# A change to a kernel

A Trainium2 kernel in raw Bass. Each change is traced through the code before it is run; then its result is given, and at the end why.

## The inputs

From the reference program:

~~~python
D_MODEL = 1024
BATCH = 1
SEQ = 256
DEPTH = 2
N_A = DEPTH // 2
N_B = DEPTH - N_A
H_A = 16
NOPE_A = 64
ROPE_A = 32
V_A = 64
Q_LORA = 768
KV_LORA = 256
WIDTH_A = H_A * V_A
QBLOCK = 128
H_B = 16
HD_B = 64
WIDTH_B = H_B * HD_B
MOBA_BLOCK = 256
MOBA_TOPK = 3
QCHUNK = 8
THETA = 10000.0
LN_EPS = 1e-5
RMS_EPS = 1e-6
ALPHA = (2 * DEPTH) ** 0.25
BETA = (8 * DEPTH) ** (-0.25)
DEPTH_2 = 1
EPS = 1e-6
GRID_W = 64
D_MIX = D_MODEL
GLA_HEADS = 4
GLA_DK = 64
GLA_DV = 128
GLA_KEY_WIDTH = GLA_HEADS * GLA_DK
GLA_WIDTH = GLA_HEADS * GLA_DV
GLA_GATE_RANK = 16
GLA_GATE_NORM = 16.0
GLA_CHUNK = 64
ATT_HEADS = 8
ATT_KV_HEADS = 2
ATT_HEAD_DIM = 64
ATT_WIDTH = ATT_HEADS * ATT_HEAD_DIM
ATT_KV_WIDTH = ATT_KV_HEADS * ATT_HEAD_DIM
Q_BLOCK = 128
ROPE_THETA = 10000.0
N_GROUPS = 8
EXPERTS_PER_GROUP = 8
N_EXPERTS = N_GROUPS * EXPERTS_PER_GROUP
TOP_K = 2
D_EXPERT = 512
MOE_BLOCK = 128
D_IN = 2336
_drawn_inputs = setup_inputs
def setup_inputs(seed=0):
    out = dict(first_inputs(seed))
    for name, value in second_inputs(seed + 1).items():
        if name != "x":
            out[name + "_2"] = value
    return out
def setup_inputs(seed=0):
    import zlib
    import numpy as np
    out = dict(_drawn_inputs(seed))
    spreads = {}
    factors = {'mla_q_norm': 8.0,
     'mla_kv_norm': 8.0,
     'gla_up_fwd_bias_2': 3.324,
     'gla_up_bwd_bias_2': 2.951,
     'gla_out_gain_2': 6.815,
     'q_norm_gain_2': 3.028,
     'k_norm_gain_2': 4.171,
     'att_out_gain_2': 3.177,
     'norm2_gain_2': 2.891,
     'b_group_2': 6.954,
     'b_expert_2': 8.0,
     'final_gain_2': 2.834}
    for name, (base, spread) in spreads.items():
        noise = np.random.default_rng([zlib.crc32(name.encode()), seed]).standard_normal(out[name].shape)
        drawn = base * np.exp(spread * noise) if base else spread * noise
        out[name] = __import__('jax').numpy.asarray(drawn.astype(out[name].dtype))
    for name, factor in factors.items():
        out[name] = (out[name] * factor).astype(out[name].dtype)
    return out
~~~

## The kernel

This version passes the check below. Parts that the changes do not touch are left out, as marked.

~~~python
from contextlib import ExitStack
import numpy as np
import concourse.bass as bass
from concourse import mybir
ALU = mybir.AluOpType
ACT = mybir.ActivationFunctionType
AX = mybir.AxisListType
F32 = mybir.dt.float32
F32R = mybir.dt.float32r
BF16 = mybir.dt.bfloat16
I32 = mybir.dt.int32
P = 128
D = 1024
SEQ = 256
TILES = SEQ // P
KD = D // P
# ... lines 17 to 20 left out
HD = 64
# ... lines 22 to 25 left out
RMS_EPS = 1e-6
GH, GDK, GDV = 4, 64, 128
GW = GH * GDK
CHUNK = 64
NCHUNK = SEQ // CHUNK
QH, KVH = 8, 2
NG, EPG = 8, 8
NE = NG * EPG
FE = 512
SLOTS = 32
GROUP = 4
# ... lines 37 to 39 left out
RING = 6
FRONT = 4
FRONT_SLOT = (4, 0, 2, 3)
SLOT = 4096
LAG = 2
BLOCKS = (
# ... lines 46 to 70 left out
def block_of(job):
    name, b, _ = job
# ... lines 73 to 87 left out
GATE_TURNED_AT = {7: 0, 11: 1, 15: 2}
KV_ORDER = [(way, step) for step in range(SEQ // 64 - 1) for way in range(2)]
RSQRT = {}
_at = 0
# ... lines 92 to 98 stand in the diff
GAIN_N1, GAIN_MIX, GAIN_N2, GAIN_ROWS = 0, 8, 16, 24
def shape_constants():
    f = np.float32
    tok = np.arange(SEQ, dtype=f)
# ... lines 103 to 112 left out
    row, col = np.floor(tok / 64).astype(f), (tok % 64).astype(f)
# ... lines 114 to 118 left out
    src, dst = i[:, None], i[None, :]
# ... lines 120 to 138 left out
    at, out = 0, {}
# ... lines 140 to 143 left out
def build(nc, t):
    where, const_cols = const_layout()
    with ExitStack() as ctx:
        def sb(name, shape, dt=F32):
            return ctx.enter_context(nc.sbuf_tensor(name, shape, dt))
        def sem(name):
            return ctx.enter_context(nc.semaphore(name))
        bank = [ctx.enter_context(nc.psum_tensor(f"bank{i}", [P, 512], F32)) for i in range(8)]
# ... lines 152 to 164 left out
        ring = sb("ring", [P, RING, SLOT])
        ring_lo = shared("ring_lo", [P, RING, SLOT], ring_at)
        consts = sb("consts", [P, const_cols])
        res = sb("res", [P, TILES, D])
# ... lines 169 to 171 left out
        expert_area = nc.alloc_sbuf_tensor_at("expert_area", [P, KD * SEQ], F32, offset=xt_at)
        spare_at = aligned()
        spare = sb("spare", [P, 2, SLOT])
        def within_spare(name, shape, at, dt=F32):
# ... lines 176 to 187 left out
        wide = sb("wide", [P, TILES, D])
# ... lines 189 to 192 left out
        early_down = nc.alloc_sbuf_tensor_at("early_down", [P, SLOT], F32, offset=val_at)
# ... lines 194 to 206 left out
        small = sb("small", [P, 512])
# ... lines 208 to 211 left out
        rstd = sb("rstd", [P, RSQRT_COLS])
# ... lines 213 to 219 left out
        def const(name):
            a, n = where[name]
            return consts[:, a:a + n]
# ... lines 223 to 248 left out
        final_row = tmp[:, 1, :]
# ... lines 250 to 257 left out
        hidden_t = unused[:, 1024:1152]
# ... lines 259 to 261 left out
        top1, best1, top1_negative, top2, best2, ratio = (small[:, a:a + 2] for a in (168, 170, 172, 174, 176, 178))
        share, share1, share2 = (small[:, a:a + 2] for a in (180, 182, 184))
        logits = small[:, 0:2 * (NG + NE)].rearrange("p (t n) -> p t n", t=TILES)
        routing = tmp[:, 0, :].rearrange("p (t n) -> p t n", t=TILES)
        g_work, g_low = routing[:, :, 0:NG], routing[:, :, NG:2 * NG]
        work1, hot1, second, work2, chosen, part2 = (routing[:, :, a:a + NE] for a in (16, 80, 144, 208, 272, 336))
        q_scale = small[:, 192:194]
        logit_bank = bank[6:8]
        ranks_in = [bank[6][:, P:P + NE], bank[2][:, 0:NE]]
        counts_in = bank[3][:, 0:NE]
        routed = wide.rearrange("p t (c k) -> p t c k", c=KD)
        last_weighted = tmp[:, 0, 0:4 * P].rearrange("p (e t s) -> p e t s", e=2, t=TILES)
# ... lines 274 to 279 stand in the diff
        x_landed = [sem(f"x_landed{i}") for i in range(3)]
        warm_set = sem("warm_set")
        first_chunk_hi = sem("first_chunk_hi")
        first_chunk_split = sem("first_chunk_split")
# ... lines 284 to 291 left out
        row_landed = sem("row_landed")
# ... lines 293 to 354 left out
        first_gate_up_landed = [sem(f"first_gate_up_landed{i}") for i in range(GROUP)]
        first_down_landed = [sem(f"first_down_landed{i}") for i in range(GROUP)]
        first_part_used = sem("first_part_used")
        second_gate_up_landed = [sem(f"second_gate_up_landed{i}") for i in range(GROUP)]
        second_down_landed = [sem(f"second_down_landed{i}") for i in range(GROUP)]
# ... lines 360 to 368 left out
        hidden_ready = sem("hidden_ready")
        hidden_t_ready = sem("hidden_t_ready")
        down_in_psum = sem("down_in_psum")
# ... lines 372 to 383 stand in the diff
        res_kept = sem("res_kept")
        gates_ready = sem("gates_ready")
        act_chain = sem("act_chain")
        dve_chain = sem("dve_chain")
        out_ready = sem("out_ready")
        out_stored = sem("out_stored")
# ... lines 390 to 470 left out
        def _(sp):
            sp.dma_start(consts[:, 0:P], t["consts"][:, 0:P]).then_inc(ident_landed, 16)
            x_rows = t["x"].rearrange("b (t p) d -> p (b t) d", p=P)
            w_rows = t["mla_w_in"][0][:, 0:512].rearrange("(c p) n -> p c n", p=P)
            for i in range(4):
                if i < 3:
                    part = (slice(0, 256), slice(256, 512), slice(512, D))[i]
                    sp.dma_start(res[:, :, part], x_rows[:, :, part]).then_inc(x_landed[i], 16)
                sp.dma_start(quarter_of(i)[0].rearrange("p (c n) -> p c n", c=2),
                             w_rows[:, 2 * i:2 * i + 2, :]).then_inc(quarter_signal(i), 16)
            def load_small():
                for at, src in ((slice(0, Q_LORA), t["mla_q_norm"]), (slice(Q_LORA, D), t["mla_kv_norm"])):
                    sp.dma_start(latent_row[:, at], src.to_broadcast([P, src.shape[1]])).then_inc(latent_row_landed, 16)
                rows = ((GAIN_N1, t["norm1_gain_2"], 8),
# ... lines 485 to 490 left out
                for dst, src in ((router_b[:, 0:NG], t["b_group_2"]), (router_b[:, NG:], t["b_expert_2"]),
                                 (head_gain[:, 0:HD], t["q_norm_gain_2"]), (head_gain[:, HD:], t["k_norm_gain_2"])):
                    sp.dma_start(dst, src.to_broadcast([P, src.shape[1]])).then_inc(small_landed, 16)
                sp.dma_start(pick_gain[:], t["norm2_gain_2"][0].rearrange("(p c) -> p c", c=KD)).then_inc(
# ... lines 495 to 503 left out
            for b, (name, kc, first, n) in enumerate(BLOCKS):
# ... lines 505 to 510 left out
                dst = ring[:, slot_of(b), 0:kc * n].rearrange("p (c n) -> p c n", c=kc)
                sp.dma_start(dst, src).then_inc(block_landed[b % FRONT], 16)
                if b == 13:
                    load_router()
                if b == 2:
                    load_small()
                    sp.dma_start(consts[:, P:], t["consts"][:, P:]).then_inc(consts_landed, 16)
            def gate_or_up(name, e, dst, signal):
                src = t[name][0, bass.ds(e, 1)].rearrange("e (p c) f -> p (e c f)", c=KD)
                sp.dma_start(dst, src).then_inc(signal, 16)
            def down(e, dst, signal):
                src = t["w_down_2"][0, bass.ds(e, 1)].rearrange("e (p k) n -> p (e k n)", k=4)
                sp.dma_start(dst, src).then_inc(signal, 16)
# ... lines 524 to 533 left out
            def down_taken(count):
                return lambda: sp.wait_ge(down_in_psum, count)
            def load_further_experts(first, rounds, before=0):
                with sp.Fori(0, rounds) as r:
                    for i in range(GROUP):
                        taken = before + first + GROUP * r + (GROUP - 1 + i)
                        load_expert(GROUP * r + (first + GROUP + i), i % 2, hidden_taken(taken), down_taken(taken))
            def load_last_expert():
# ... lines 542 to 558 stand in the diff
                down(1, ring[:, 5, :], first_down_landed[1])
                projected("w_in_2", 4)
                gate_or_up("w_up_2", 0, ring[:, 1, :], first_gate_up_landed[0])
                down(0, ring[:, 2, :], first_down_landed[0])
                sp.wait_ge(decay_in_psum, 2)
                sp.wait_ge(gqa_ready, 2)
                gate_or_up("w_up_2", 3, spare[:, 1, :], first_gate_up_landed[3])
                sp.wait_ge(gla_intra, 2)
                down(2, early_down[:], first_down_landed[2])
                gate_or_up("w_up_2", 1, extra[:, 1, :], first_gate_up_landed[1])
# ... lines 569 to 588 left out
            for part in range(4):
# ... lines 590 to 594 left out
                for k, name in enumerate(("w_gate_2", "w_up_2")):
                    sp.dma_start(ring[:, k, at], t[name][0, 4].rearrange("(p c) f -> p (c f)", c=KD)[:, at]).then_inc(
# ... lines 597 to 617 left out
            for e in range(9, 3 * GROUP):
                load_expert(e, e % 2, hidden_taken(e - 1), down_taken(e - 1))
            load_further_experts(2 * GROUP, ROUNDS - 4)
            for i in range(GROUP - 1):
                e = NE - GROUP + i
                load_expert(e, i % 2, hidden_taken(e - 1), down_taken(e - 1))
            load_last_expert()
            sp.wait_ge(routing_ready, 1)
            most = sp.value_load(largest[0:1, 0:1], min_val=0, max_val=SEQ)
            with sp.If(most > SLOTS):
                with sp.Fori(1, PASSES) as p:
# ... lines 629 to 638 stand in the diff
            def scale_gla_heads(r, n):
                pool.wait_ge(rsqrt_done, n + 1)
                for tile in range(TILES):
                    o = wide[:, tile, 0:512]
# ... lines 643 to 656 left out
            def zero_other_heads():
                pool.wait_ge(proj_in_psum, JOB["moba_w_in", 0, 1] + 1)
                pairs = q_b.rearrange("p (c two) s -> p c two s", two=2)
                for odd in range(2):
                    rows = slice(HD * (1 - odd), HD * (2 - odd))
                    nc.gpsimd.memset(pairs[rows, :, odd, :], 0.0).then_inc(q_b_zeroed, 1)
# ... lines 663 to 673 left out
            for name, (n, a, w) in RSQRT.items():
# ... lines 675 to 679 left out
                nc.gpsimd.tensor_tensor(rstd[:, a:a + w], var[:, a:a + w], power[:, 0:w], ALU.pow).then_inc(
# ... lines 681 to 688 left out
        def _(act):
            def split_first(i):
                w, _, hi = quarter_of(i)
                act.wait_ge(quarter_signal(i), 16)
                if i == 0:
                    nc.scalar.copy(hi[:, 0:512], w[:, 0:512]).then_inc(first_chunk_hi, 1)
                    nc.scalar.copy(hi[:, 512:1024], w[:, 512:1024]).then_inc(hi_ready, 1)
                else:
                    nc.scalar.copy(hi, w).then_inc(hi_ready, 1)
            def split_second(i):
                w, _, hi = quarter_of(i, 1)
                act.wait_ge(second_quarter_signal(i), 16)
                nc.scalar.copy(hi, w).then_inc(hi_ready, 1)
            def turned_hi(i):
                act.wait_ge(tr_in_psum, i + 1)
                nc.scalar.copy(first_part(xt_hi, i), turned_part(i)).then_inc(x_hi_drained, 1)
# ... lines 705 to 712 left out
            def load_row(dst, src, signal):
                act.dma_start(dst, src.rearrange("(a n) -> a n", a=1).to_broadcast([P, src.shape[0]])).then_inc(
                    signal, 16)
# ... lines 716 to 721 left out
            def squares(src, column, spare=tmp[:, 0, :]):
                return nc.scalar.activation(spare[:, 0:src.shape[-1]], src, ACT.Square,
                                            accum_out=small[:, column:column + 1])
            chain = [0]
            def link(ins):
                chain[0] += 1
                ins.then_inc(act_chain, 1)
                act.wait_ge(act_chain, chain[0])
            def split_hi(b, piece, chunks=range(4)):
                k, w, _, hi = piece_of(b, piece)
# ... lines 732 to 930 left out
            def norm1(tile):
                n, a, _ = RSQRT[f"norm1t{tile}"]
                act.wait_ge(rsqrt_done, n + 1)
                return rstd[:, a:a + 1]
            def take_att(b, tile):
                r = norm1(tile)
                src = start_job(("w_in_2", b, tile))
                if b == 0:
                    nc.scalar.mul(z_in[:, tile, :], src[:, 0:32], r)
                    nc.scalar.mul(att_q[:, tile, 0:384], src[:, 32:416], r).then_inc(proj_in_sbuf, 1)
                else:
                    nc.scalar.mul(att_q[:, tile, 384:512], src[:, 0:128], r)
                    nc.scalar.mul(att_kv[:, tile, :], src[:, 128:384], r).then_inc(proj_in_sbuf, 1)
# ... lines 944 to 954 left out
            for tile in range(TILES):
# ... lines 956 to 959 left out
                nc.scalar.activation(log, log, ACT.Ln, bias=const("ones")[:, 0:1]).then_inc(decay_log, 1)
            for tile in range(TILES):
# ... lines 962 to 964 left out
                nc.scalar.mul(gla_qk[:, tile, GW:512], src[:, GW:512], norm1(tile)).then_inc(proj_in_sbuf, 1)
            for tile in range(TILES):
# ... lines 967 to 979 left out
                nc.scalar.mul(val[:, tile, 0:512], src[:], norm1(tile)).then_inc(proj_in_sbuf, 1)
# ... lines 981 to 987 left out
            for tile in range(TILES):
                act.wait_ge(gla_intra, tile + 1)
                o = wide[:, tile, 0:512].rearrange("p (a o e) -> p a o e", a=2, o=2)
                for odd in range(2):
                    src = gla_bank[tile][odd][:, 0:256].rearrange("p (a e) -> p a e", a=2)
                    nc.scalar.copy(o[:, :, odd, :], src).then_inc(gla_copied, 1)
            softmax_groups()
            act.wait_ge(gla_gated, 2)
            for tile in range(TILES):
                act.wait_ge(proj_in_sbuf, JOB["w_out_2", 1, tile] + 1)
                squares(res[:, tile, :], 186 + tile, unused).then_inc(sumsq_done, 1)
                n, a, _ = RSQRT[f"norm2t{tile}"]
                act.wait_ge(rsqrt_done, n + 1)
                nc.scalar.mul(routed[:, tile].rearrange("p c k -> p k c"),
                              res[:, tile, :].rearrange("p (k c) -> p k c", c=KD), rstd[:, a:a + 1]).then_inc(
# ... lines 1003 to 1009 left out
            def silu_gate(n, i):
                act.wait_ge(hidden_in_psum, GROUP * n + (i + 1))
                nc.scalar.activation(act_g, hidden_in[:, 0:P], ACT.Silu).then_inc(silu_done, 1)
            def drain_down(n, i):
                act.wait_ge(down_in_psum, GROUP * n + (i + 1))
                nc.scalar.copy(expert_out[SLOTS * i:SLOTS * i + SLOTS, 0:256], down_in[0:32, :])
                nc.scalar.copy(expert_out[SLOTS * i:SLOTS * i + SLOTS, 256:512],
                               down_in[32:64, :]).then_inc(down_drained_act, 1)
            def expert_rounds(rounds, base):
                with act.Fori(0, rounds) as r:
                    for i in range(GROUP):
                        silu_gate(base + r, i)
                        drain_down(base + r, i)
# ... lines 1023 to 1054 stand in the diff
            def link(ins):
                chain[0] += 1
                ins.then_inc(dve_chain, 1)
                dve.wait_ge(dve_chain, chain[0])
            def rsqrt(name):
                n, a, w = RSQRT[name]
                dve.wait_ge(rsqrt_done, n + 1)
                return rstd[:, a:a + w]
            def ask(name, ins):
                ins.then_inc(rsqrt_asked, 1)
            def variances(name):
                n, a, w = RSQRT[name]
                return var[:, a:a + w]
            tr = [0]
            def drain(dst, gain=None, rows=P, width=512):
# ... lines 1070 to 1075 left out
                else:
                    blocks = width // P
                    ins = nc.vector.tensor_tensor(dst, src, gain.rearrange("p (c a) -> p c a", a=1).to_broadcast(
# ... lines 1079 to 1148 left out
            for k in range(2):
                g = head_gain[:, HD * k:HD * k + HD]
                pairs = g.rearrange("p (d two) -> p d two", two=2)
                scale = HD ** -0.5 if k == 0 else 1.0
                for tile in range(TILES):
# ... lines 1154 to 1156 left out
                    for x in range(2):
                        dst = rope_g[:, 2 * k + 1, at].rearrange("p (d two) -> p d two", two=2)[:, :, x]
# ... lines 1159 to 1469 left out
                    link(rope_b(x, tile, heads, rope_g[:, k, at], rope_g[:, k + 1, at], "pairs", 0))
# ... lines 1471 to 1502 left out
            def mask_scores(tile):
# ... lines 1504 to 1506 left out
                for way in range(2):
                    mask = const("cum_fwd" if way == 0 else "cum_bwd")[:, P:2 * P].bitcast(I32)
                    for odd in range(2):
                        dst = (masked, masked_back)[way][:, tile, :].rearrange("p (a o s) -> p a o s", a=2, o=2)[:, :, odd, :]
# ... lines 1511 to 1565 left out
            def choose(tile):
# ... lines 1567 to 1570 left out
                nc.vector.scalar_tensor_tensor(logits[:, tile, :], logit_bank[tile][:, 0:NG + NE], r, router_b[:],
                                               ALU.mult, ALU.add).then_inc(logits_taken, 1)
# ... lines 1573 to 1592 left out
                nc.vector.scalar_tensor_tensor(chosen[:, tile, :], work2[:, tile, :], best2[:, at], hot1[:, tile, :],
                                               ALU.is_equal, ALU.add).then_inc(mask_ready, 1)
# ... lines 1595 to 1600 left out
            def onehot_of(r, tile):
                nc.vector.tensor_tensor(
                    onehot[:, tile, :].rearrange("p (e s) -> p e s", e=GROUP),
                    const("iota").rearrange("p (e s) -> p e s", e=1).to_broadcast([P, GROUP, SLOTS]),
                    rank[:, tile, bass.ds(GROUP * r, GROUP)].rearrange("p (e s) -> p e s", s=1).to_broadcast(
                        [P, GROUP, SLOTS]), ALU.is_equal).then_inc(onehot_ready, 1)
# ... lines 1607 to 1644 left out
            def hidden_of(x):
                dve.wait_ge(silu_done, x + 1)
                gate_up = [a.rearrange("p (q k) -> p k q", k=4) for a in (act_g, hidden_in[:, P:2 * P])]
                nc.vector.tensor_tensor(hidden.rearrange("p (k q) -> p k q", k=4), *gate_up, ALU.mult).then_inc(
                    hidden_ready, 1)
                dve.wait_ge(hidden_ready, x + 1)
                nc.vector.transpose(hidden_t, hidden).then_inc(hidden_t_ready, 1)
            def drain_down(n, i):
                dve.wait_ge(down_in_psum, GROUP * n + i + 1)
                nc.vector.tensor_copy(expert_out[SLOTS * i:SLOTS * i + SLOTS, 512:768], down_in[64:96, :])
                nc.vector.tensor_copy(expert_out[SLOTS * i:SLOTS * i + SLOTS, 768:1024],
                                      down_in[96:128, :]).then_inc(down_drained_dve, 1)
            def expert_round(r, n, following=True, taken=False):
# ... lines 1658 to 1660 left out
                if following:
                    dve.wait_ge(onehot_ready, 3 * n + 3)
                    onehots(r + 1)
                take_back(n)
# ... lines 1665 to 1670 stand in the diff
                for e in range(2):
                    slots = slice(P - SLOTS * (2 - e), P - SLOTS * (1 - e))
                    for tile in range(TILES):
                        last = nc.vector.tensor_copy(
                            last_weighted[:, e, tile, :].rearrange("p (j s) -> p j s", j=4),
                            weighted[:, tile, slots].rearrange("p (j s) -> p j s", j=1).to_broadcast([P, 4, SLOTS]))
# ... lines 1677 to 1679 left out
                for i in range(GROUP):
                    hidden_of(GROUP * n + i)
                    if i == 0:
                        dve.wait_ge(last_back_in_psum, 1)
# ... lines 1684 to 1692 stand in the diff
            nc.vector.tensor_copy(largest[:], small[:, 190:191]).then_inc(routing_ready, 1)
            dve.wait_ge(gates_exp, 2)
            link(nc.vector.scalar_tensor_tensor(share, ratio, 1.0, g_sum, ALU.add, ALU.mult))
            link(nc.vector.reciprocal(share1, share))
            link(nc.vector.tensor_tensor(share2, share1, ratio, ALU.mult))
# ... lines 1698 to 1701 left out
            link(last)
# ... lines 1703 to 1714 left out
            with dve.If(most > SLOTS):
                dve.wait_ge(final_in_psum, TILES)
                with dve.Fori(1, PASSES) as p:
                    dve.wait_ge(onehot_ready, 3 * ROUNDS * p)
                    nc.vector.tensor_scalar(rank[:], rank[:], -float(SLOTS), None, ALU.add).then_inc(rank_moved, 1)
                    dve.wait_ge(rank_moved, p)
                    onehots(0)
                    with dve.Fori(0, ROUNDS - 1) as r:
# ... lines 1723 to 1753 stand in the diff
            def transposes(blocks):
                n = tr[0]
                if n >= 2:
                    pe.wait_ge(tr_in_sbuf, n - 1)
                for i, x in enumerate(blocks):
                    rows, cols = x.shape[0], x.shape[-1]
                    last = nc.tensor.transpose(tr_bank[n % 2][0:cols, P * i:P * i + rows], x, ident[0:rows, 0:rows])
# ... lines 1761 to 1765 left out
            def project(job, between=()):
# ... lines 1767 to 1769 left out
                _, kc, _, width = BLOCKS[b]
# ... lines 1771 to 1782 left out
            def project_piece(job, piece, chunks=range(4)):
                n = JOB[job]
                tile, b = job[2], block_of(job)
                k, _, lo, hi = piece_of(b, piece)
                per = BLOCKS[b][1] // 2
                lo, hi = (a.rearrange("p (c n) -> p c n", c=per) for a in (lo, hi))
                dst = proj_bank[n % 2][:, 0:BLOCKS[b][3]]
# ... lines 1790 to 1804 left out
            def project_keys(part, tile):
                n = JOB["mla_w_ukv", part, tile]
                k, _, lo, hi = piece_of(block_of(("mla_w_ukv", 0, 0)), part // 2)
# ... lines 1808 to 1829 left out
            def attention_pairs(kind, scores, values, last_job, beside):
                def score(p):
                    h, tile = heads_of(p)
                    keys, dst = keys_of(tile), pair_bank(p)
# ... lines 1834 to 1838 left out
                    for j in range(2):
                        lhs, rhs = scores(h + j, tile, keys)
                        last = nc.tensor.matmul(dst[:, keys * j:keys * j + keys], lhs, rhs, start=(j == 0), stop=(j == 1),
                                                skip_group_check=True)
# ... lines 1843 to 1919 left out
            def first_quarter(i):
                _, lo, hi = (a.rearrange("p (c n) -> p c n", c=2) for a in quarter_of(i))
# ... lines 1922 to 2141 left out
            for tile in range(TILES):
                for h in range(GH):
                    pair, odd = h // 2, h % 2
                    rows = slice(GDK * odd, GDK * odd + GDK)
                    for j in range(2):
                        chunk = 2 * tile + j
                        ways = [(0, chunk - 1)] * (chunk > 0) + [(1, NCHUNK - 2 - chunk)] * (chunk < NCHUNK - 1)
                        for k, (way, step) in enumerate(ways):
                            nc.tensor.matmul(gla_bank[tile][odd][CHUNK * j:CHUNK * j + CHUNK, GDV * pair:GDV * pair + GDV],
# ... lines 2151 to 2153 left out
                                             skip_group_check=True)
            for tile in range(TILES):
                for h in range(GH):
                    pair, odd = h // 2, h % 2
                    last = nc.tensor.matmul(gla_bank[tile][odd][:, GDV * pair:GDV * pair + GDV], masked[:, tile, P * h:P * h + P],
                                            val[:, tile, GDV * h:GDV * h + GDV], start=False, stop=True,
                                            skip_group_check=True)
# ... lines 2161 to 2196 left out
            def pick_first(tile):
                pe.wait_ge(onehot_ready, tile + 1)
                pe.wait_ge(routed_ready, tile + 1)
                for c in range(KD):
                    last = nc.tensor.matmul(bank[c // 4][:, P * (c % 4):P * (c % 4) + P], routed[:, tile, c, :],
                                            onehot[:, tile, :], start=(tile == 0 and c % 4 == 0), stop=(tile == TILES - 1),
                                            skip_group_check=True)
# ... lines 2204 to 2212 left out
            nc.tensor.matmul(ranks_in[1], const("ones"), chosen[:, 0, :], start=True, stop=False, skip_group_check=True)
# ... lines 2214 to 2219 left out
            nc.tensor.matmul(ranks_in[1], const("tri"), chosen[:, 1, :], start=False, stop=True,
                             skip_group_check=True).then_inc(ranks_in_psum, 1)
            for tile in range(TILES):
                last = nc.tensor.matmul(counts_in, const("ones"), chosen[:, tile, :], start=(tile == 0),
                                        stop=(tile == 1))
# ... lines 2225 to 2252 left out
            def down(down_w, chunks):
                w = down_w if isinstance(down_w, list) else [down_w[:, D * k:D * k + D] for k in range(4)]
                for k in chunks:
                    for j in range(4):
                        last = nc.tensor.matmul(down_in[SLOTS * j:SLOTS * j + SLOTS, :],
                                                hidden_t[:, SLOTS * k:SLOTS * k + SLOTS],
                                                w[k][:, 256 * j:256 * j + 256], start=(k == 0), stop=(k == 3))
                if k == 3:
                    last.then_inc(down_in_psum, 1)
            def down_drained(x):
                pe.wait_ge(down_drained_act, x)
                pe.wait_ge(down_drained_dve, x)
# ... lines 2265 to 2276 left out
            def expert(n, i, fixed=None, unsignalled=0):
                x = GROUP * n + i
                gate_up, down_w = gate_up_of(fixed, i), down_of(fixed, i)
# ... lines 2280 to 2299 left out
                if i:
                    down_drained(x)
                down(down_w, range(4))
            def expert_round(n, fixed=None, unsignalled=0):
# ... lines 2304 to 2307 left out
                for i in range(GROUP):
                    expert(n, i, fixed, unsignalled)
                pe.wait_ge(back_ready, n + 1)
                down_drained(GROUP * n + GROUP)
                for k in range(4):
                    tile, half = k // 2, k % 2
# ... lines 2314 to 2319 stand in the diff
                pe.wait_ge(last_weighted_ready, 1)
                for e in range(2):
                    for tile in range(TILES):
# ... lines 2323 to 2328 stand in the diff
                rows = slice(0, SLOTS * 2)
                for tile in range(TILES):
                    for half in range(2):
                        at = slice(512 * half, 512 * half + 512)
# ... lines 2333 to 2364 stand in the diff
            most = pe.value_load(largest[0:1, 0:1], min_val=0, max_val=SEQ)
            with pe.Fori(2, ROUNDS - 1) as r:
# ... lines 2367 to 2372 stand in the diff
def kernel(**inputs):
    import concourse.bacc as bacc
    from concourse.bass_utils import run_bass_kernel_spmd as run
    nc = bacc.Bacc("TRN2", target_bir_lowering=False, num_devices=1,
                   dynamic_dma_scratch_size=1024)
    arrays = {name: np.ascontiguousarray(a) for name, a in inputs.items()}
    arrays["consts"] = np.concatenate(list(shape_constants().values()), axis=1)
# ... lines 2380 to 2384 left out
~~~

## The check

Each version is built for the chip and then run in the instruction-level simulator with its race detector on. The run must end, and the outputs must be finite and agree with the reference within bounds. A version can fail by a data race, a semaphore race, a deadlock, NaN or inf, wrong values, a read of memory that it has not written, or a refusal by the build. The simulator fills memory that was never written with NaN and refuses most reads of bytes that still belong to an earlier tile.

## Change 1, to the kernel above

~~~diff
--- before.py
+++ after.py
@@ -92,7 +92,7 @@
 for _n, (_name, _w) in enumerate((("mla", 4), ("ln0t0", 1), ("ln0t1", 1), ("ln1t0", 1), ("ln1t1", 1),
                                   ("norm1t0", 1), ("norm1t1", 1),
                                   ("qk", 20), ("gla", 8), ("att0", 1), ("att1", 1),
-                                  ("norm2t0", 1), ("norm2t1", 1), ("finalt0", 1), ("finalt1", 1))):
+                                  ("norm2t0", 1), ("norm2t1", 1), ("final", 2))):
     RSQRT[_name] = (_n, _at, _w)
     _at += _w
 RSQRT_COLS = _at
@@ -274,6 +274,12 @@
         last_back = tmp[:, 0, 4 * P:8 * P]
         last_out = [weighted.rearrange("p t s -> p (t s)"), onehot.rearrange("p t s -> p (t s)")]
         final_sum = [[bank[4], bank[5]], [bank[6], bank[7]]]
+        last_down_in = [bank[0][:, 0:P], bank[3][:, 2 * P:3 * P]]
+        gain_row = early_down[0:1, 0:D]
+        last_sum = early_down[:, D:D + 512]
+        square_out = [early_down[:, a:a + 512] for a in (D + 512, 2 * D, 2 * D + 512)]
+        square_dve = early_down[:, 3 * D:3 * D + 512]
+        idle_bank = bank[1]
         hidden_in = bank[2][:, 0:2 * P]
         back_in, down_in = bank[3][:, 0:2 * P], bank[3][:, 2 * P:4 * P]
         late_down = [tmp[:, 1, :], res[:, 0, :], tmp[:, 0, :], res[:, 1, :]]
@@ -372,12 +378,18 @@
         down_drained_act = sem("down_drained_act")
         down_drained_dve = sem("down_drained_dve")
         last_landed = [sem(f"last_landed{i}") for i in range(4)]
+        last_half_in_psum = sem("last_half_in_psum")
+        last_half_act = sem("last_half_act")
+        last_half_dve = sem("last_half_dve")
+        row_in_psum = sem("row_in_psum")
+        row_ready = sem("row_ready")
         last_weighted_ready = sem("last_weighted_ready")
         last_back_in_psum = sem("last_back_in_psum")
         last_back_ready = sem("last_back_ready")
         final_begun = sem("final_begun")
         final_in_psum = sem("final_in_psum")
         final_squared = sem("final_squared")
+        first_half_squared = sem("first_half_squared")
         row_multiplied = sem("row_multiplied")
         out_ready_act = sem("out_ready_act")
         sum_in_psum = sem("sum_in_psum")
@@ -542,17 +554,17 @@
                 e = NE - 1
                 gate_up = ring[:, 3:5, :].rearrange("p m (c f) -> p m c f", c=KD)
                 hidden_taken(e - 1)()
-                src = t["w_gate_2"][0, e].rearrange("(p c) f -> p c f", c=KD)
-                sp.dma_start(gate_up[:, 0], src).then_inc(last_landed[0], 16)
-                src = t["w_up_2"][0, e].rearrange("(p c) f -> p c f", c=KD)
                 for half in range(2):
                     at = slice(4 * half, 4 * half + 4)
-                    sp.dma_start(gate_up[:, 1, at], src[:, at]).then_inc(last_landed[half], 16)
+                    for k, name in enumerate(("w_gate_2", "w_up_2")):
+                        src = t[name][0, e].rearrange("(p c) f -> p c f", c=KD)
+                        sp.dma_start(gate_up[:, k, at], src[:, at]).then_inc(last_landed[half], 16)
                 down_taken(e - 1)()
-                src = t["w_down_2"][0, e].rearrange("(p k) n -> p (k n)", k=4)
+                src = t["w_down_2"][0, e].rearrange("(p k) n -> p k n", k=4)
+                dst = ring[:, 2, :].rearrange("p (k n) -> p k n", k=4)
                 for half in range(2):
-                    at = slice(2048 * half, 2048 * half + 2048)
-                    sp.dma_start(ring[:, 2, at], src[:, at]).then_inc(last_landed[2 + half], 16)
+                    at = slice(512 * half, 512 * half + 512)
+                    sp.dma_start(dst[:, :, at], src[:, :, at]).then_inc(last_landed[2 + half], 16)
             def load_first_experts():
                 projected("w_in_2", 3)
                 gate_or_up("w_gate_2", 0, ring[:, 0, :], first_gate_up_landed[0])
@@ -629,10 +641,9 @@
                     for e in range(GROUP):
                         load_expert(e, e % 2, hidden_taken(NE * p + (e - 1)), down_taken(NE * p + (e - 1)))
                     load_further_experts(0, ROUNDS - 1, NE * p)
-            for n, (tile, at) in enumerate(((0, 0), (0, 512), (1, 512))):
-                half = slice(at, at + 512)
-                sp.wait_ge(out_ready, n + 1)
-                sp.dma_start(t["out"][0, tile * P:(tile + 1) * P, half], wide[:, tile, half]).then_inc(out_stored, 16)
+            for tile in range(TILES):
+                sp.wait_ge(out_ready, tile + 1)
+                sp.dma_start(t["out"][0, tile * P:(tile + 1) * P, 512:D], wide[:, tile, 512:D]).then_inc(out_stored, 16)
             sp.wait_ge(out_stored, 16 * 4)
         @block.gpsimd
         def _(pool):
@@ -1023,32 +1034,41 @@
             expert_rounds(ROUNDS - 1, 0)
             act.wait_ge(routing_ready, 1)
             most = act.value_load(largest[0:1, 0:1], min_val=0, max_val=SEQ)
-            load_row(final_row, t["final_gain_2"], row_landed)
+            act.dma_start(gain_row, t["final_gain_2"].rearrange("(a n) -> a n", a=1)).then_inc(row_landed, 16)
             for i in range(GROUP):
                 silu_gate(ROUNDS - 1, i)
                 if i < 2:
                     drain_down(ROUNDS - 1, i)
-                else:
+                elif i == 2:
                     act.wait_ge(down_in_psum, NE - GROUP + i + 1)
-                    nc.scalar.copy(last_out[i - 2][0:64, :], down_in[0:64, :]).then_inc(down_drained_act, 1)
+                    nc.scalar.copy(last_out[0][0:64, :], down_in[0:64, :]).then_inc(down_drained_act, 1)
+            def final_squares(tile, half):
+                return nc.scalar.activation(square_out[2 * half + tile], final_sum[tile][half][:], ACT.Square,
+                                            accum_out=small[:, 144 + 2 * half + tile:145 + 2 * half + tile])
+            act.wait_ge(last_half_in_psum, 1)
+            nc.scalar.copy(last_out[1][0:64, 0:P], last_down_in[0][0:64, :]).then_inc(last_half_act, 1)
+            def first_half_squares(multiplied):
+                final_squares(0, 0).then_inc(first_half_squared, 1)
+                act.wait_ge(row_multiplied, multiplied + 1)
+                final_squares(1, 0).then_inc(first_half_squared, 1)
+            act.wait_ge(final_in_psum, 1)
+            first_half_squares(0)
+            act.wait_ge(down_in_psum, NE)
+            nc.scalar.copy(last_out[1][0:64, P:2 * P], last_down_in[1][0:64, :]).then_inc(down_drained_act, 1)
             with act.If(most > SLOTS):
                 with act.Fori(1, PASSES) as p:
                     expert_rounds(ROUNDS, ROUNDS * p)
                 act.wait_ge(sum_in_psum, ALL_SUMS)
-            for tile in range(TILES):
-                act.wait_ge(final_in_psum, tile + 1)
-                if tile:
-                    act.wait_ge(row_multiplied, 1)
-                for half in range(2):
-                    k = 2 * tile + half
-                    last = nc.scalar.activation(expert_area[:, 512 * k:512 * k + 512], final_sum[tile][half][:],
-                                                ACT.Square, accum_out=small[:, 144 + k:145 + k])
-                last.then_inc(final_squared, 1)
-            n, a, _ = RSQRT["finalt1"]
+                first_half_squares(2)
+            act.wait_ge(final_in_psum, 2)
+            final_squares(0, 1).then_inc(final_squared, 1)
+            n, a, _ = RSQRT["final"]
             act.wait_ge(rsqrt_done, n + 1)
-            nc.scalar.mul(wide[:, 1, 0:512], wide[:, 1, 0:512], rstd[:, a:a + 1]).then_inc(out_ready_act, 1)
-            act.wait_ge(out_ready_act, 1)
-            act.dma_start(t["out"][0, P:2 * P, 0:512], wide[:, 1, 0:512]).then_inc(out_stored, 16)
+            for tile in range(TILES):
+                nc.scalar.mul(wide[:, tile, 0:512], res[:, tile, 0:512], rstd[:, a + tile:a + tile + 1]).then_inc(
+                    out_ready_act, 1)
+                act.wait_ge(out_ready_act, tile + 1)
+                act.dma_start(t["out"][0, tile * P:(tile + 1) * P, 0:512], wide[:, tile, 0:512]).then_inc(out_stored, 16)
         @block.vector
         def _(dve):
             chain = [0]
@@ -1665,6 +1685,12 @@
                 for i in range(GROUP):
                     hidden_of(GROUP * n + i)
                     drain_down(n, i)
+            def first_half_multiplied(squared):
+                for tile in (1, 0):
+                    if tile == 0:
+                        dve.wait_ge(first_half_squared, squared + 1)
+                    nc.vector.tensor_tensor(res[:, tile, 0:512], final_sum[tile][0][:], final_row[:, 0:512],
+                                            ALU.mult).then_inc(row_multiplied, 1)
             def last_round(n):
                 weights(n, n)
                 dve.wait_ge(onehot_ready, 3 * n + 3)
@@ -1684,9 +1710,19 @@
                         nc.vector.tensor_copy(last_back, bank[0][:]).then_inc(last_back_ready, 1)
                     if i < 2:
                         drain_down(n, i)
-                    else:
+                        dve.wait_ge(row_in_psum, i + 1)
+                        nc.vector.tensor_copy(final_row[:, 512 * i:512 * i + 512], idle_bank[:]).then_inc(row_ready, 1)
+                    elif i == 2:
                         dve.wait_ge(down_in_psum, GROUP * n + i + 1)
-                        nc.vector.tensor_copy(last_out[i - 2][64:P, :], down_in[64:P, :]).then_inc(down_drained_dve, 1)
+                        nc.vector.tensor_copy(last_out[0][64:P, :], down_in[64:P, :]).then_inc(down_drained_dve, 1)
+                dve.wait_ge(last_half_in_psum, 1)
+                nc.vector.tensor_copy(last_out[1][64:P, 0:P], last_down_in[0][64:P, :]).then_inc(last_half_dve, 1)
+                dve.wait_ge(final_in_psum, 1)
+                dve.wait_ge(row_ready, 2)
+                first_half_multiplied(0)
+                dve.wait_ge(down_in_psum, NE)
+                nc.vector.tensor_copy(last_out[1][64:P, P:2 * P], last_down_in[1][64:P, :]).then_inc(
+                    down_drained_dve, 1)
             take_picked(0)
             dve.wait_ge(total_in_psum, 1)
             link(nc.vector.tensor_reduce(small[:, 190:191], counts_in, AX.X, ALU.max))
@@ -1723,31 +1759,19 @@
                         expert_round(r, ROUNDS * p + r)
                     expert_round(ROUNDS - 1, ROUNDS * p + (ROUNDS - 1), False)
                 dve.wait_ge(sum_in_psum, ALL_SUMS)
-            def ask_final(tile):
-                dve.wait_ge(final_squared, tile + 1)
-                a = 144 + 2 * tile
-                link(nc.vector.tensor_tensor(small[:, 148 + tile:149 + tile], small[:, a:a + 1], small[:, a + 1:a + 2],
-                                             ALU.add))
-                ask(f"finalt{tile}", nc.vector.tensor_scalar(variances(f"finalt{tile}"), small[:, 148 + tile:149 + tile],
-                                                             1 / D, RMS_EPS, ALU.mult, ALU.add))
-            dve.wait_ge(row_landed, 16)
+                first_half_multiplied(2)
             dve.wait_ge(final_in_psum, 2)
-            for half in range(2):
-                at = slice(512 * half, 512 * half + 512)
-                last = nc.vector.tensor_tensor(wide[:, 1, at], final_sum[1][half][:], final_row[:, at], ALU.mult)
-            last.then_inc(row_multiplied, 1)
-            def scaled_half(half, r):
-                at = slice(512 * half, 512 * half + 512)
-                nc.vector.scalar_tensor_tensor(wide[:, 0, at], final_sum[0][half][:], r, final_row[:, at],
-                                               ALU.mult, ALU.mult).then_inc(out_ready, 1)
-            ask_final(0)
-            r = rsqrt("finalt0")
-            scaled_half(0, r)
-            ask_final(1)
-            scaled_half(1, r)
-            r = rsqrt("finalt1")
-            dve.wait_ge(row_multiplied, 1)
-            nc.vector.tensor_scalar(wide[:, 1, 512:1024], wide[:, 1, 512:1024], r, None, ALU.mult).then_inc(out_ready, 1)
+            link(nc.vector.tensor_copy(last_sum, final_sum[1][1][:]))
+            link(nc.vector.tensor_tensor_reduce(square_dve, last_sum, final_sum[1][1][:], 1.0, 0.0, ALU.mult,
+                                                ALU.add, small[:, 147:148]))
+            dve.wait_ge(final_squared, 1)
+            link(nc.vector.tensor_tensor(small[:, 148:150], small[:, 144:146], small[:, 146:148], ALU.add))
+            ask("final", nc.vector.tensor_scalar(variances("final"), small[:, 148:150], 1 / D, RMS_EPS, ALU.mult,
+                                                 ALU.add))
+            r = rsqrt("final")
+            for tile in range(TILES):
+                nc.vector.scalar_tensor_tensor(wide[:, tile, 512:D], final_sum[tile][1][:], r[:, tile:tile + 1],
+                                               final_row[:, 512:D], ALU.mult, ALU.mult).then_inc(out_ready, 1)
         @block.tensor
         def _(pe):
             tr = [0]
@@ -2314,6 +2338,13 @@
                     nc.tensor.matmul(final_sum[tile][half][:], back[:, P * tile:P * tile + P],
                                      expert_out[:, 512 * half:512 * half + 512], start=False, stop=False,
                                      skip_group_check=True).then_inc(sum_in_psum, 1)
+            def row_broadcast(half):
+                nc.tensor.matmul(idle_bank[:], const("ones")[0:1, :], gain_row[:, 512 * half:512 * half + 512],
+                                 start=True, stop=True).then_inc(row_in_psum, 1)
+            def stay_awake(n):
+                pairs = consts[:, 0:2 * P].bitcast(BF16)
+                for _ in range(n):
+                    nc.tensor.matmul(idle_bank[:], pairs[:, 0:P], pairs, start=True, stop=True)
             def last_round(n):
                 pick_tokens(n)
                 expert(n, 0)
@@ -2323,6 +2354,8 @@
                         k = TILES * e + tile
                         last = nc.tensor.transpose(bank[0][:, P * k:P * k + P], last_weighted[:, e, tile, :], ident)
                 last.then_inc(last_back_in_psum, 1)
+                pe.wait_ge(row_landed, 16)
+                row_broadcast(0)
                 expert(n, 1)
                 pe.wait_ge(back_ready, n + 1)
                 down_drained(GROUP * n + 2)
@@ -2333,32 +2366,58 @@
                         last = nc.tensor.matmul(final_sum[tile][half][:], back[rows, P * tile:P * tile + P],
                                                 expert_out[rows, at], start=False, stop=False, skip_group_check=True)
                 last.then_inc(final_begun, 1)
-                def packed_sums(e):
+                pe.wait_ge(row_ready, 1)
+                row_broadcast(1)
+                def packed_sums():
                     pe.wait_ge(last_back_ready, 1)
-                    down_drained(GROUP * n + e + 3)
+                    down_drained(GROUP * n + 3)
                     for turn in range(2):
-                        pe.wait_ge(final_begun, 2 * e + turn + 1)
+                        pe.wait_ge(final_begun, turn + 1)
                         for tile, j in ((0, turn), (0, 2 + turn), (1, 1 - turn), (1, 3 - turn)):
                             rows = slice(SLOTS * j, SLOTS * j + SLOTS)
                             last = nc.tensor.matmul(final_sum[tile][j // 2][:, 256 * (j % 2):256 * (j % 2) + 256],
-                                                    last_back[rows, P * (2 * e + tile):P * (2 * e + tile) + P],
-                                                    last_out[e][rows, :], start=False, stop=(e == 1 and turn == 1),
+                                                    last_back[rows, P * tile:P * tile + P],
+                                                    last_out[0][rows, :], start=False, stop=False,
                                                     skip_group_check=True)
-                            if e and turn and j >= 2:
-                                last.then_inc(final_in_psum, 1)
-                        if not (e and turn):
-                            last.then_inc(final_begun, 1)
+                        last.then_inc(final_begun, 1)
+                def last_down(half):
+                    pe.wait_ge(last_landed[2 + half], 16)
+                    w = ring[:, 2, :].rearrange("p (k n) -> p k n", k=4)
+                    for k in range(4):
+                        for j in range(4):
+                            at = 512 * half + P * j
+                            last = nc.tensor.matmul(last_down_in[half][SLOTS * j:SLOTS * j + SLOTS, :],
+                                                    hidden_t[:, SLOTS * k:SLOTS * k + SLOTS], w[:, k, at:at + P],
+                                                    start=(k == 0), stop=(k == 3))
+                    last.then_inc((last_half_in_psum, down_in_psum)[half], 1)
+                def last_sums(half):
+                    if half == 0:
+                        pe.wait_ge(last_half_act, 1)
+                        pe.wait_ge(last_half_dve, 1)
+                    else:
+                        down_drained(GROUP * n + GROUP)
+                    for turn in range(4):
+                        pe.wait_ge(final_begun, 3 + 3 * half + turn)
+                        for tile in range(TILES):
+                            j = (turn + 2 * tile) % 4
+                            rows = slice(SLOTS * j, SLOTS * j + SLOTS)
+                            last = nc.tensor.matmul(final_sum[tile][half][:, P * j:P * j + P],
+                                                    last_back[rows, P * (2 + tile):P * (2 + tile) + P],
+                                                    last_out[1][rows, P * half:P * half + P], start=False,
+                                                    stop=(turn == 3), skip_group_check=True)
+                        last.then_inc(final_in_psum if turn == 3 else final_begun, 1)
                 expert(n, 2)
-                packed_sums(0)
+                packed_sums()
                 i, x = GROUP - 1, GROUP * n + GROUP - 1
                 for half in range(2):
-                    pe.wait_ge(last_landed[half], 16 * (2 - half))
+                    pe.wait_ge(last_landed[half], 32)
                     gate_and_up(i, ring[:, 3:5, :], range(4 * half, 4 * half + 4))
+                    if half == 0:
+                        stay_awake(10)
                 hidden_turned(x)
                 for half in range(2):
-                    pe.wait_ge(last_landed[2 + half], 16)
-                    down(ring[:, 2, :], (2 * half, 2 * half + 1))
-                packed_sums(1)
+                    last_down(half)
+                    last_sums(half)
             for n in range(2):
                 expert_round(n, fixed=n)
             pe.wait_ge(routing_ready, 1)
@@ -2367,6 +2426,8 @@
                 expert_round(r)
             last_round(ROUNDS - 1)
             with pe.If(most > SLOTS):
+                pe.wait_ge(first_half_squared, 2)
+                pe.wait_ge(row_multiplied, 2)
                 with pe.Fori(1, PASSES) as p:
                     with pe.Fori(0, ROUNDS) as r:
                         expert_round(ROUNDS * p + r, unsignalled=1)
~~~

### Trace

1. Diff in order:
   - RSQRT: `finalt0`, `finalt1` (1+1 columns) become `final` (2).
   - Aliases: `last_down_in` in banks 0 and 3, `gain_row`, `last_sum`, `square_out`, `square_dve` in `early_down`, `idle_bank` = bank 1. Six semaphores are added.
   - SP: the last expert's gate/up is loaded by chunk halves and its down by column halves; two output stores remain on SP.
   - ACT: one-row gain DMA, half drains, first-half squares, scaling and storing of columns 0:512.
   - DVE: row copies, half drains, first-half products into `res`, one final request.
   - PE: `row_broadcast`, `stay_awake`, `last_down`, `last_sums`, two waits in the `If`.

2. Does RSQRT stay consistent? Width stays 2, so `RSQRT_COLS` is unchanged. DVE asks once for `final`, and ACT and DVE wait `n + 1`. The visible GpSimd loop computes `var[:, a:a + w]` once. Counts match.

3. Do the aliases overlap? In `early_down`, `gain_row` is 0:1024 of row 0, `last_sum` 1024:1536, `square_out` 1536, 2048 and 2560, `square_dve` 3072:3584, all inside 4096. Expert 2's down weights lived there. The ACT DMA is issued after `expert_rounds(ROUNDS - 1, 0)`, which waited on `down_in_psum` up to 60, so that reader is finished. Other tensors over `val_at` are in lines left out.

4. Last-expert loads. Each half puts two DMAs on `last_landed[half]`, and PE waits 32, the full total, for both. Down: `dst[:, :, 512*half : +512]`, one DMA per semaphore, PE waits 16. `last_down` reads `w[:, k, 512*half + 128*j : +128]`, inside the landed half.

5. Bank 1 and the gain row. `row_broadcast(0)` follows `expert(n, 0)`, which consumes the picked tokens drained from banks 0 and 1; its exact waits are left out. The operands are `ones[0:1, :]` and `gain_row`, K=1, M=128, N=512: one full bank, and PE waited `row_landed` 16. DVE at i=0 waits `row_in_psum` 1, copies, and increments `row_ready`. PE then runs expert 1, waits `down_drained(GROUP*n+2)`, waits `row_ready` 1 and broadcasts half 1. DVE at i=1 drains before waiting `row_in_psum` 2, so no cycle forms.

6. Can `stay_awake(10)` overwrite bank 1 while DVE copies the second half of the row? No `row_ready` 2 wait stands on PE. However, `packed_sums` ran `down_drained(GROUP*n + 3)`, and DVE's third drain follows the i=1 copy on DVE. The Trainium skill's PSUM page says VectorE's queue is strict FIFO, and its VectorE page says a held or drained successor starts after the pipeline empties; DVE also waited on semaphores for `hidden_of(2)` in between. The copy is covered by that drain's increment. The operands are bf16 views, [128,128] and [128,512], output [128,512] fp32: legal. Columns 128:256 of the constants are not identified, but no line reads this result.

7. Are `last_down_in` banks free? Bank 0 held the transposes; DVE's copy increments `last_back_ready`, awaited in `packed_sums`. Bank 3's `down_in` was drained to `GROUP*n+3` before. `last_down` starts once per quadrant j at k=0, so no `first_mm` clears another group's bits. ACT reads quadrants 0-1 and DVE quadrants 2-3, which the PSUM page allows at the same time.

8. `final_begun` by hand: first sums 1; packed turns wait 1, 2 and give 2, 3. `last_sums(0)` waits 3, 4, 5, 6, with increments to 4, 5, 6, then `final_in_psum` 1. `last_sums(1)` waits 6, 7, 8, 9, with increments to 7, 8, 9, then `final_in_psum` 2. Each turn puts j into `final_sum[0]` and (j+2)%4 into `final_sum[1]`, different banks; two row tiles meet in one bank only across a completed wait. Between turn 3 of half 0 and turn 0 of half 1 the banks are 4, 6 and then 5, 7. Every j is visited for both tiles.

9. Drain counts with n = 15: ACT has 60 + 3 + 1 = 64; DVE the same. `last_sums(1)` waits 64. `down_in_psum` reaches 64 in `last_down(1)`, which ACT and DVE await with `NE`. `last_sums(0)` needs only the two half semaphores, both raised before any wait on `final_in_psum`.

10. First-half reads. After `final_in_psum` 1, ACT squares bank 4 while DVE multiplies bank 6. DVE then waits `first_half_squared` 1 before bank 4, and ACT waits `row_multiplied` 1 before bank 6. No same-bank pair overlaps and no cycle exists. PE meanwhile touches banks 3, 5, 7. DVE waited `row_ready` 2 for its own row. `res[:, tile, 0:512]` served as `late_down` for a fixed round, long finished.

11. The `If` branch. PE waits both counters at 2 before adding to banks 4 and 6. After `ALL_SUMS`, ACT raises `first_half_squared` to 3, DVE raises `row_multiplied` to 3, ACT waits 3, DVE waits 3. The products are recomputed from the full sums. `wide`, needed by later picks, is not written before that point, which is why `res` holds the products. `onehot` reuse is behind DVE's `final_in_psum` 2.

12. Final statistics. ACT reads bank 5 while DVE copies bank 7, then reduces `last_sum` against bank 7: one PSUM input, as the PSUM page demands. Columns: 144 = (tile 0, half 0), 145 = (1, 0), 146 = (0, 1), 147 = (1, 1). The add of 144:146 and 146:148 yields each tile's total, after `final_squared` 1 and a link. Whether the positional order of `tensor_tensor_reduce` fits the builder is not shown; the Trainium skill does not say.

13. Output. ACT multiplies `res` by each tile's column, ordered behind the products through the request and `rsqrt_done`. DVE reads bank 5 after ACT's square finished. Four stores give 64, matching `out_stored`, and the four rectangles cover the output.

14. No certain fault was found. Small risks remain: the reduce's signature, an unseen overlap at `val_at`, and arbitrary bf16 patterns in the dummy matmuls. The riskiest new access is the write to bank 1 by `stay_awake`, closed by `down_drained(GROUP * n + 3)` in `packed_sums`. The forecast is that the check is met.

Verdict before the run: it passes the check (chance of passing: 77 in 100).

### Result

The version passed the check. It also gave the right result on a Trainium2 chip.

## Why change 1 passed

A near version failed with a data race:

~~~text
RaceCondition: Single-core race (core 0)
READ(small) without proper synchronization with prior op WRITE(small) which is DVE instruction #1011, but this READ is only synchronized with DVE instructions through #1010.
Prior Instruction I-2649 : DVE TENSOR_TENSOR_REDUCE wait:S[dve_chain]>=89 out=[dt.float32@early_down_64_set+3072:[[4096, 128], [1, 512]], dt.float32@small_set+147:[[512, 128], [1, 1]]] in=[dt.float32@early_down_64_set+1024:[[4096, 128], [1, 512]], dt.float32@bank7_set:[[512, 128], [1, 512]], 0, 1] isa_opcode=174 verify=True op_name=TENSOR_TENSOR_REDUCE rd1_en=True subdim=0 shape=CustomDveShape.TTSS imm2=0.0 row=2 perf_max=0 stateful=False 
[cut]
~~~

From that version to this one:

~~~diff
--- before.py
+++ after.py
@@ -1763,6 +1763,6 @@
             dve.wait_ge(final_in_psum, 2)
             link(nc.vector.tensor_copy(last_sum, final_sum[1][1][:]))
-            nc.vector.tensor_tensor_reduce(square_dve, last_sum, final_sum[1][1][:], 1.0, 0.0, ALU.mult,
-                                           ALU.add, small[:, 147:148])
+            link(nc.vector.tensor_tensor_reduce(square_dve, last_sum, final_sum[1][1][:], 1.0, 0.0, ALU.mult,
+                                                ALU.add, small[:, 147:148]))
             dve.wait_ge(final_squared, 1)
             link(nc.vector.tensor_tensor(small[:, 148:150], small[:, 144:146], small[:, 146:148], ALU.add))
~~~

The easiest place to break is the final statistics on the Vector engine. `tensor_tensor_reduce` writes the accumulated square sum of tile 1's second half to `small[:, 147:148]`, and the next Vector instruction adds `small[:, 144:146]` and `small[:, 146:148]`.

Between them stands `dve.wait_ge(final_squared, 1)`, which orders only the Scalar engine's sums. It says nothing about column 147. The outer `link(...)` adds an increment of `dve_chain` on the reduce and a wait for it, so the add starts after the column has landed.

The near version lacked exactly that `link`. Its message names the write `small_set+147` by DVE instruction #1011, the `TENSOR_TENSOR_REDUCE`, and a read synchronized only through #1010. The cut message does not print the reader; it is likely the add. The link on the copy before the reduce still existed, as `wait:S[dve_chain]>=89` shows, so #1010 is likely that copy.

The deciding rule is in the message, and the Trainium skill's VectorE page agrees: the drain between two Vector instructions does not make a same-engine read-after-write safe. The page measured stale reads of a one-column statistic used as the next instruction's scalar operand. Whether this add would read stale data on a chip in the near version: not run.

The trace in hindsight. The forecast was right. Step 12 decided it: it placed the add "after `final_squared` 1 and a link", the very link whose removal gave the race, though it did not say that `final_squared` alone leaves column 147 unordered. Recounted: `final_begun` waits 3 to 6 and 6 to 9, drains 60 + 3 + 1 = 64, stores 4 × 16 = 64.

The pass settles the doubts of step 14: the order of the reduce's arguments is accepted, no unseen tensor at `val_at` spoiled the result, and the bit patterns in `stay_awake` did no harm. Steps 3 and 5 rested partly on left-out lines, for `val_at` and for the waits inside `expert`. The `If` branch of step 11 is not shown to have been taken.

When a change adds a Vector reduce whose one-column result feeds the next Vector instruction, check that a wait that covers the reduce's completion, or an explicit drain, stands between them; a wait on another engine's semaphore, such as `final_squared` here, does not order that column unless that engine had itself waited for the reduce.
